# A change to a kernel

A Trainium2 kernel in raw Bass. Each change is traced through the code before it is run; then its result is given, and at the end why.

## The inputs

From the reference program:

~~~python
D_MODEL = 2048
BATCH = 1
SEQ = 256
DEPTH = 1
DEC_BATCH = 8
DEC_SEQ = 8
PAST_LEN = 2048
PAGE_SIZE = 128
SSM_WIDTH = 1024
SSM_GROUP_SIZE = 16
SSM_GROUPS = SSM_WIDTH // SSM_GROUP_SIZE
SSM_STATE = 64
DT_MIN = 0.001
DT_MAX = 0.1
HEAD_DIM = 128
HEADS_PER_GROUP = 4
WINDOWS = (128, 512, 2048)
DILATIONS = (1, 4, 16)
N_DIL_GROUPS = len(WINDOWS)
N_ATTN_HEADS = N_DIL_GROUPS * HEADS_PER_GROUP
QKV_WIDTH = N_ATTN_HEADS * HEAD_DIM
ATTN_OUT_WIDTH = HEADS_PER_GROUP * HEAD_DIM
ATTN_Q_BLOCK = 128
IN_SPLITS = (SSM_WIDTH, SSM_WIDTH + QKV_WIDTH, SSM_WIDTH + 2 * QKV_WIDTH,
             SSM_WIDTH + 3 * QKV_WIDTH, SSM_WIDTH + 3 * QKV_WIDTH + D_MODEL)
IN_WIDTH = SSM_WIDTH + 3 * QKV_WIDTH + 2 * D_MODEL
PEER_HEADS = 8
PEER_N_KEYS = 128
PEER_EXPERTS = PEER_N_KEYS ** 2
PEER_TOPK = 16
PEER_HALF_DIM = 128
PEER_QUERY_DIM = 2 * PEER_HALF_DIM
PEER_TOKEN_BLOCK = 128
DEEPNORM_ALPHA = (2.0 * DEPTH) ** 0.25
DEEPNORM_BETA = (8.0 * DEPTH) ** -0.25
LN_EPS = 1e-5
~~~

The reference program's inputs, by name, type and shape:

~~~text
x_prompt: float32 [1, 256, 2048]
x_sample: float32 [8, 8, 2048]
cache_kv_w128: float32 [8, 128, 2, 4, 128]
cache_kv_w512: float32 [8, 512, 2, 4, 128]
cache_kv_w2048: float32 [8, 2048, 2, 4, 128]
state_ssm: float32 [8, 64, 64, 2]
w_in: float32 [2048, 9728]
ssm_log_dt: float32 [64]
ssm_a_re: float32 [64, 64]
ssm_a_im: float32 [64, 64]
ssm_b_re: float32 [64, 64, 16]
ssm_b_im: float32 [64, 64, 16]
ssm_c_re: float32 [64, 16, 64]
ssm_c_im: float32 [64, 16, 64]
ssm_d: float32 [1024]
ssm_w_glu: float32 [1024, 1024]
w_branch_ssm: float32 [1024, 2048]
w_branch_attn: float32 [512, 2048]
w_out: float32 [2048, 2048]
ln1_g: float32 [2048]
ln1_b: float32 [2048]
peer_w_q: float32 [2048, 2048]
peer_sub_keys_1: float32 [128, 128]
peer_sub_keys_2: float32 [128, 128]
peer_u: float32 [16384, 2048]
peer_v: float32 [16384, 2048]
ln2_g: float32 [2048]
ln2_b: float32 [2048]
~~~

## The kernel

This version passes the check below. Parts that the changes do not touch are left out, as marked.

~~~python
from contextlib import ExitStack, contextmanager
import numpy as np
import concourse.bass as bass
from concourse import mybir
F32 = mybir.dt.float32
I32 = mybir.dt.int32
U32 = mybir.dt.uint32
ALU = mybir.AluOpType
ACT = mybir.ActivationFunctionType
AX = mybir.AxisListType
P = 128
D = 2048
KT = D // P
SEQ = 256
NB, NS = 8, 8
SAMPLE = NB * NS
T = SEQ + SAMPLE
PT = SEQ // P
TOK_TILES = [(0, P), (1, P), (2, SAMPLE)]
WS = 1024
QUADS = WS // P
STILES = 64 * 64 // P
PER_QUAD = STILES // QUADS
NFIN = 1 + NB
HD = 128
NG, NJ = 3, 4
WINDOWS, DILS = (128, 512, 2048), (1, 4, 16)
NHEAD = NG * NJ
QKV_TILES = 3 * NHEAD
CLASSES = (1, 4, NS)
CBLK = sum(CLASSES)
CSLOTS = 2
FAR = 1.0e30
PH, PK, PTOP = 8, 128, 16
EXPERTS = PH * PTOP
TILE_HEADS = (PH, PH, PH // 2)
CHUNK = 4
URING, VRING = 4, 8
ALPHA = 2.0 ** 0.25
EPS = 1e-5
NEG = -3.0e38
ROUND = 1.5 * 2.0 ** 23
TWO_PI_HI = 6.28125
TWO_PI_LO = 2.0 * float(np.pi) - TWO_PI_HI
PI_SAFE = 3.1415925
RING = 4
WSLOT = KT * P
PER_HEAD = 3 * NG
N_PRE = 4
N_SSM = N_PRE + 2 * QUADS
FILL = 8
O_FILL = N_PRE + QUADS
N_X = QUADS + QKV_TILES
N_GLU = N_X + QUADS // 2
N_MERGE = N_GLU + 3 * KT
N_OUT = N_MERGE + KT
N_ALL = N_OUT + KT
assert N_SSM + (NJ - 1) * FILL == N_X
class Chain:
    def __init__(self, eng, sem):
        self.eng, self.sem, self.done, self.base, self.i, self.per = eng, sem, 0, 0, None, 0
    def link(self, ins):
        self.done += 1
        ins.then_inc(self.sem, 1)
        if self.i is None:
            self.eng.wait_ge(self.sem, self.done)
        else:
            self.eng.wait_ge(self.sem, self.i * self.per + self.done)
    @contextmanager
    def loop(self, steps, per):
        base = self.done
        with self.eng.Fori(0, steps) as i:
            self.i, self.per = i, per
            yield i
        assert self.done - base == per, (self.done - base, per)
        self.i, self.done = None, base + steps * per
class Region:
    def __init__(self, arena, lo, hi):
        self.arena, self.at, self.hi = arena, lo, hi
    def take(self, *shape):
        n = int(np.prod(shape))
        lo = self.at
        self.at += n + n % 2
        assert self.at <= self.hi, (self.at, self.hi, shape)
        v = self.arena[:, lo:lo + n]
        if len(shape) > 1:
            c = "abcd"[:len(shape)]
            v = v.rearrange(f"p ({' '.join(c)}) -> p {' '.join(c)}", **dict(zip(c[1:], shape[1:])))
        return v
def spread(ap, dim, n):
    shape = list(ap.shape)
    return ap.unsqueeze(dim).to_broadcast(shape[:dim] + [n] + shape[dim:])
def layer_kernel(nc, A, O):
    with ExitStack() as ctx:
        COLS = 53200
        arena = ctx.enter_context(nc.sbuf_tensor("arena", [P, COLS], F32))
        ps = ctx.enter_context(nc.psum_tensor("ps", [P, 8, 512], F32))
        def sem(name):
            return ctx.enter_context(nc.semaphore(name))
        r = Region(arena, 0, COLS)
        xT = r.take(KT, T)
        ring = r.take(RING, WSLOT)
        ident = r.take(P)
        lo_qkv = r.at
        qkv = r.take(QKV_TILES, T)
        lo_g = r.at
        gT = r.take(QUADS, T)
        lo_a = r.at
        r = Region(arena, lo_a, COLS)
        rot = r.take(2, STILES, SEQ)
        hi_rot = r.at
        mag = r.take(STILES)
        fre = r.take(STILES)
        fim = r.take(STILES)
        h0m = r.take(STILES, 2, NB)
        rotx = r.take(2, 2, T)
        magx = r.take(2, T)
# ... lines 118 to 121 left out
        gw = r.take(2, T)
        hs = r.take(2, 2, T)
        hi_m = r.at
        uq = r.take(T)
        ypre = r.take(T)
        braw = r.take(2, P)
        craw = r.take(2, P)
        bbq = r.take(2, P)
        btq = r.take(2, P)
        ccq = r.take(2, P)
        dskip = r.take(QUADS)
# ... lines 133 to 219 left out
        wsem = [sem(f"weights_{k}") for k in range(RING)]
        used = sem("tile_multiplied")
        evac = sem("tile_evacuated")
# ... lines 223 to 230 left out
        bb_ready, bt_done, bt_ready = sem("b_scaled"), sem("b_transposed"), sem("b_staged")
        cc_ready = sem("c_staged")
        bu_ready, bu_free = sem("bu_ready"), sem("bu_free")
        rotx_ready, magx_ready = sem("rotx_ready"), sem("magx_ready")
        h_ready, y_done, fin_done = sem("h_ready"), sem("y_done"), sem("final_copied")
        ypre_ready, g_ready = sem("ypre_ready"), sem("gelu_ready")
# ... lines 237 to 267 left out
        def hold(eng):
            eng.sem_inc(passed, 1)
        def slot(k):
            return ring[:, k, :].rearrange("p (k m) -> p k m", m=P)
        block = ctx.enter_context(nc.Block())
        @block.sync
        def _(sp):
            def load(k, src, cols=WSLOT):
                sp.dma_start(ring[:, k, 0:cols], src).then_inc(wsem[k], 16)
            def w(n, k=None):
                load(n % RING, A["w"][n])
            for c in range(4):
                sp.dma_start(xT[:, 4 * c:4 * c + 4, :], A["xT"][:, 4 * c:4 * c + 4, :]).then_inc(x_in[c], 16)
                if c == 0:
                    w(0)
# ... lines 283 to 286 left out
                w(n)
            sp.dma_start(braw, A["ssm_b"][0]).then_inc(b_in, 16)
            sp.dma_start(craw, A["ssm_c"][0]).then_inc(c_in, 16)
            with sp.Fori(0, QUADS // 2) as i:
                for k in range(RING):
                    sp.wait_ge(used, i * RING + (k + 1))
                    load(k, A["w"][i * RING + (N_PRE + k)])
                    if k % 2 == 1:
                        q = i * 2 + k // 2
                        sp.wait_ge(bb_ready, q + 1)
                        sp.dma_start(braw, A["ssm_b"][q + 1]).then_inc(b_in, 16)
                        sp.wait_ge(cc_ready, q + 1)
                        sp.dma_start(craw, A["ssm_c"][q + 1]).then_inc(c_in, 16)
            for n in range(N_SSM, N_SSM + RING - 1):
                sp.wait_ge(used, n - RING + 1)
                w(n)
            sp.wait_ge(fin_done, STILES + 2)
            sp.dma_start(O["ssm"], fin).then_inc(stored, 16)
            sp.wait_ge(g_ready, QUADS + 1)
            for dst, name in ((dist, "dist"), (slopes, "slopes")):
                sp.dma_start(dst, A[name]).then_inc(att_in, 16)
            sp.dma_start(dist_c[0:SAMPLE], A["dist_c"]).then_inc(att_in, 16)
            sp.dma_start(dist_n[0:SAMPLE], A["dist_n"]).then_inc(att_in, 16)
            def caches(j, bs, name, buf, sems, used_):
                for b in bs:
                    sp.wait_ge(used_, j * NB + (b + 1))
                    sp.dma_start(buf[:, b % CSLOTS], A[name][j * NB + b]).then_inc(sems[b % CSLOTS], 16)
            def keys(j, *bs):
                caches(j, bs, "k_cache", kc, kcs, k_used)
            def values(j, *bs):
                caches(j, bs, "v_cache", vc, vcs, v_used)
            def fill(j, x):
                sp.wait_ge(used, j * FILL + (N_SSM + x - RING + 1))
                load(x % RING, A["w"][j * FILL + (N_SSM + x)])
            with sp.Fori(0, NJ - 1) as j:
                keys(j, 0, 1)
                values(j, 0, 1)
                fill(j, 3)
                keys(j, 2, 3)
                fill(j, 4)
                keys(j, 4, 5)
                fill(j, 5)
                keys(j, 6, 7)
                fill(j, 6)
                values(j, 2, 3)
                fill(j, 7)
                values(j, 4, 5)
                fill(j, 8)
                values(j, 6, 7)
                fill(j, 9)
                fill(j, 10)
            j = NJ - 1
            keys(j, 0, 1)
            values(j, 0, 1)
            fill(j, 3)
            keys(j, 2, 3, 4, 5)
            fill(j, 4)
            keys(j, 6, 7)
            values(j, 2, 3)
            fill(j, 5)
            values(j, 4, 5)
            fill(j, 6)
            values(j, 6, 7)
            fill(j, 7)
            sp.wait_ge(evac, N_X)
            for j in range(NJ):
                sp.dma_start(O["kv"][:, 2 * NG * j:2 * NG * (j + 1), :],
                             qkv[:, PER_HEAD * j + NG:PER_HEAD * (j + 1), :]).then_inc(stored, 16)
            assert (N_MERGE - N_GLU - RING) % (2 * RING) == RING and 3 * KT % RING == 0
            with sp.Fori(0, (N_MERGE - N_GLU - RING) // RING) as i:
                for k in range(RING):
                    sp.wait_ge(used, i * RING + (N_GLU + k + 1))
                    load(k, A["w"][i * RING + (N_GLU + RING + k)])
            sp.wait_ge(o_ready, NJ + 1)
# ... lines 361 to 386 left out
        def _(pe):
# ... lines 388 to 390 left out
            def matmuls(out, lhs, rhs, n, skip=False):
                for k in range(n):
                    ins = pe.matmul(out, lhs(k), rhs(k), start=(k == 0), stop=(k == n - 1))
                return ins
            def project(k, bank):
                return matmuls(ps[:, bank, 0:T], lambda t: slot(k)[:, t, :], lambda t: xT[:, t, :], KT)
            for n in range(N_PRE):
                pe.wait_ge(wsem[n], 16)
                if n >= 2:
                    pe.wait_ge(evac, n - 1)
                for t in range(KT):
                    if n == 0 and t % 4 == 0:
                        pe.wait_ge(x_in[t // 4], 16)
                    ins = pe.matmul(ps[:, n % 2, 0:T], slot(n)[:, t, :], xT[:, t, :], start=(t == 0), stop=(t == KT - 1))
                ins.then_inc(used, 1)
            def tile(i, k):
                pe.wait_ge(wsem[k], i * 16 + 32)
                pe.wait_ge(evac, i * RING + (N_PRE + k - 1))
                project(k, k % 2).then_inc(used, 1)
            def b_u(i, j):
                pe.wait_ge(bu_free, i * PER_QUAD + (j + 1))
                lo = 32 * j
                for part in range(2):
                    ins = pe.matmul(ps[:, 2 + 2 * (j % 2) + part, 0:T], btq[lo:lo + 32, part, :],
                                    uq[lo:lo + 32, :], start=True, stop=True)
                ins.then_inc(bu_ready, 1)
            def c_h(i, j):
                lo = 32 * j
                pe.wait_ge(h_ready, i * PER_QUAD + (j + 3))
                for part in range(2):
                    ins = pe.matmul(ps[lo:lo + 32, 6, 0:T], ccq[:, part, lo:lo + 32], hs[:, j % 2, part, :],
                                    start=(part == 0), stop=(part == 1))
                ins.then_inc(y_done, 1)
            with pe.Fori(0, QUADS // 2) as i:
                for k in (0, 2):
                    q = i * 2 + k // 2
                    tile(i, k)
                    pe.wait_ge(bb_ready, q + 1)
                    pe.wait_ge(bt_ready, q + 1)
                    for part in range(2):
                        ins = pe.transpose(ps[:, 7, part * P:part * P + P], bbq[:, part, :], ident)
                    ins.then_inc(bt_done, 1)
                    pe.wait_ge(bt_ready, q + 2)
                    pe.wait_ge(evac, q * 2 + (N_PRE + 1))
                    b_u(q, 0)
                    b_u(q, 1)
                    tile(i, k + 1)
                    pe.wait_ge(cc_ready, q + 1)
                    pe.wait_ge(ypre_ready, q + 1)
                    c_h(q, 0)
                    b_u(q, 2)
                    c_h(q, 1)
                    b_u(q, 3)
                    c_h(q, 2)
                    c_h(q, 3)
            def heads_tile(j, f):
                pe.wait_ge(wsem[f % RING], j * (16 * FILL // RING) + 16 * ((N_SSM + f) // RING + 1))
                pe.wait_ge(evac, j * FILL + (N_SSM + f))
                project(f % RING, 7).then_inc(used, 1)
            def gate_tile(j, m):
                k = (N_X + m // 2) % RING
                if m % 2 == 0:
                    pe.wait_ge(wsem[k], 16 * ((N_X + m // 2) // RING + 1))
                if m == 0:
                    pe.wait_ge(g_ready, QUADS + 1)
                    pe.wait_ge(evac, N_X)
                else:
                    pe.wait_ge(sig_ready, m)
                s = slot(k)[:, (m % 2) * QUADS:(m % 2 + 1) * QUADS, :]
                matmuls(ps[:, 7, 0:T], lambda t: s[:, t, :], lambda t: gT[:, t, :],
                        QUADS).then_inc(used if m % 2 else glu_done, 1)
# ... lines 462 to 545 left out
                    if b % 2 == 1:
                        between(j, NB // 2 + b // 2)
            with pe.Fori(0, NJ - 1) as j:
                attention(j, heads_tile)
            attention(NJ - 1, gate_tile)
            def merge_tile(i, k):
                p = 4 * (k % 2)
                def at(t):
                    n = 3 * k + t
                    pe.wait_ge(wsem[n % RING], i * (3 * 16) + 16 * (N_GLU // RING + n // RING + 1))
                    return slot(n % RING)
                s = at(0)
                pe.wait_ge(merged, i * 4 + (k + 1))
                matmuls(ps[:, p, 0:T], lambda t: s[:, t, :], lambda t: xT[:, t, :], KT).then_inc(used, 1)
                s = at(1)
                matmuls(ps[:, p + 1, 0:T], lambda t: s[:, t, :], lambda t: xT[:, t, :], KT).then_inc(used, 1)
                s = at(2)
                matmuls(ps[:, p + 2, 0:T], lambda t: s[:, t, :], lambda t: so[:, t, :], QUADS)
                matmuls(ps[:, p + 3, 0:T], lambda t: s[:, QUADS + t, :], lambda t: qkv[:, PER_HEAD * t, :],
                        NJ).then_inc(used, 1)
# ... lines 566 to 599 left out
            def subkey_scores(i, k):
                p = k % 2
                pe.wait_ge(qh_ready, i * RING + (k + 3))
                pe.wait_ge(sx_ready, i * RING + (k + 1))
                for a, rows in TOK_TILES:
                    ins = pe.matmul(ps[0:rows, 2 + p, a * PK:(a + 1) * PK], qh[:, p, a * P:a * P + rows],
                                    k12[:, p, :], start=(a == 0), stop=(a == 2), skip_group_check=True)
                ins.then_inc(psc_done, 1)
# ... lines 608 to 641 left out
        def _(act):
# ... lines 643 to 651 left out
            def evacuate(dst, bank):
                act.activation(dst, ps[:, bank, 0:T], ACT.Copy).then_inc(evac, 1)
            for n in range(N_PRE):
                act.wait_ge(used, n + 1)
                evacuate(qkv[:, n, :], n % 2)
            def mag_row(i, j):
                act.wait_ge(h_ready, i * PER_QUAD + (j + 1))
                hold(act)
                act.activation(magx[:, j % 2, :], mask, ACT.Copy,
                               scale=mag[:, bass.ds(i * PER_QUAD + j, 1)]).then_inc(magx_ready, 1)
            act.wait_ge(su_act, 1)
            with act.Fori(0, QUADS // 2) as i:
                for k in (0, 2):
                    q = i * 2 + k // 2
                    act.wait_ge(used, q * 2 + (N_PRE + 1))
                    act.wait_ge(bu_ready, q * PER_QUAD + 1)
                    act.wait_ge(ypre_ready, q + 1)
                    evacuate(uq, 0)
                    mag_row(q, 0)
                    mag_row(q, 1)
                    act.wait_ge(bt_done, q + 2)
                    act.activation(btq, ps[:, 7, 0:2 * P].rearrange("p (a b) -> p a b", a=2),
                                   ACT.Copy).then_inc(bt_ready, 1)
                    act.wait_ge(c_in, q * 16 + 16)
                    act.wait_ge(y_done, q * PER_QUAD + 2)
                    act.activation(ccq[:, 0, :], craw[:, 0, :], ACT.Copy)
                    act.activation(ccq[:, 1, :], craw[:, 1, :], ACT.Copy, scale=-1.0).then_inc(cc_ready, 1)
                    act.wait_ge(used, q * 2 + (N_PRE + 2))
                    hold(act)
                    evacuate(qkv[:, i * 2 + (N_PRE + k // 2), :], 1)
                    mag_row(q, 2)
                    mag_row(q, 3)
                    act.wait_ge(ypre_ready, q + 2)
                    hold(act)
                    act.activation(gT[:, i * 2 + k // 2, :], ypre, ACT.Gelu_apprx_tanh).then_inc(g_ready, 1)
            def heads_tile(j, f):
                act.wait_ge(used, j * FILL + (N_SSM + f + 1))
                hold(act)
                evacuate(qkv[:, j * FILL + (O_FILL + f), :], 7)
            def gate_tile(j, m):
                if m % 2 == 0:
                    act.wait_ge(glu_done, m // 2 + 1)
                else:
                    act.wait_ge(used, N_X + m // 2 + 1)
                if m >= 2:
                    act.wait_ge(so_ready, m - 1)
                act.activation(sig[:, m % 2, :], ps[:, 7, 0:T], ACT.Sigmoid).then_inc(sig_ready, 1)
            def attention(j, between):
                act.wait_ge(evac, j * PER_HEAD + (2 * PER_HEAD - 1))
                act.wait_ge(k_used, j * NB + 2)
                hold(act)
                act.activation(qs, qkv[:, bass.ds(j * PER_HEAD, NG), :], ACT.Copy, scale=HD ** -0.5).then_inc(qs_ready, 1)
                act.wait_ge(vt_done, j + 2)
                act.activation(vtok.rearrange("p a g d -> p a (g d)"), ps[:, 0:PT, 0:NG * P], ACT.Copy)
                act.activation(vnew[0:SAMPLE], ps[0:SAMPLE, 2, 0:NG * P].rearrange("p (g d) -> p g d", g=NG),
                               ACT.Copy).then_inc(vt_ready, 1)
                def exp(w, s, rows):
                    act.wait_ge(mx, j * 3 + (w + 1))
                    act.activation(s, s, ACT.Exp, bias=st[0:rows, w, 0:1], accum_out=st[0:rows, w, 1:2]).then_inc(ex, 1)
                exp(0, s0, P)
                exp(1, s1, P)
                for f in range(3):
                    between(j, f)
                exp(2, scn[0:SAMPLE], SAMPLE)
                between(j, 3)
                act.wait_ge(pt_done, j * 3 + 2)
                act.activation(pt0, ps[:, 3, 0:NG * P].rearrange("p (g d) -> p g d", g=NG), ACT.Copy).then_inc(pt_ready, 1)
                act.wait_ge(pt_done, j * 3 + 3)
                act.activation(pt1[:, 0:4, :], ps[:, 4, :].rearrange("p (g d) -> p g d", g=4), ACT.Copy)
                act.activation(pt1[:, 4:6, :], ps[:, 2, 0:2 * P].rearrange("p (g d) -> p g d", g=2),
                               ACT.Copy).then_inc(pt_ready, 1)
                act.wait_ge(pt_done, j * 3 + 4)
                blocks_ = ps[:, 1, 0:2 * NG * SAMPLE].rearrange("p (g d) -> p g d", g=2 * NG)
                act.activation(ptc, blocks_[:, 0:NG, :], ACT.Copy)
                act.activation(ptn[0:SAMPLE], blocks_[0:SAMPLE, NG:2 * NG, :], ACT.Copy).then_inc(pt_ready, 1)
                for f in range(4, FILL):
                    between(j, f)
                act.wait_ge(v_used, j * NB + (NB + 2))
                hold(act)
                act.activation(qkv[:, bass.ds(j * PER_HEAD, 1), :], ps[:, 0:1, 0:T], ACT.Copy).then_inc(o_ready, 1)
            with act.Fori(0, NJ - 1) as j:
                attention(j, heads_tile)
            attention(NJ - 1, gate_tile)
            with act.Fori(0, KT // 4) as i:
                for k in range(4):
                    act.wait_ge(used, i * 12 + (N_GLU + 3 * k + 2))
                    act.wait_ge(merged, i * 4 + (k + 1))
                    b0 = 4 * (k % 2)
# ... lines 740 to 767 left out
            def gate_exp(a):
                act.wait_ge(gd_ready, a + 1)
                g = gate[:, a, 0:TILE_HEADS[a] * PTOP]
                act.activation(g, g, ACT.Exp).then_inc(ge_ready, 1)
            def chunk_gelu(a, h, c):
                act.wait_ge(u_used, h * PTOP + (a * EXPERTS + CHUNK * (c + 1) + URING))
                act.activation(gel[:, c % 2, :], act_[:, c % 2, :],
                               ACT.Gelu_apprx_tanh).then_inc(gelu_ready, 1)
            def norm_sqrt(a, rows):
                act.wait_ge(l2_sq, a + 1)
                act.activation(lnr[0:rows, 1:2], lnr[0:rows, 0:1], ACT.Sqrt).then_inc(rs_ready, 1)
# ... lines 779 to 791 left out
        def _(pool):
# ... lines 793 to 795 left out
            def rotation(i, j):
                pool.wait_ge(h_ready, i * PER_QUAD + (j + 1))
                hold(pool)
                s = i * PER_QUAD + j
                dst = rotx[:, j % 2]
                pool.tensor_copy(dst[:, :, 0:SEQ], rot[:, :, s, :])
                pool.tensor_copy(dst[:, :, SEQ:T].rearrange("p c (b l) -> p c b l", b=NB),
                                 spread(rot[:, :, s, 0:NS], 2, NB)).then_inc(rotx_ready, 1)
            def keep_final(i, j):
                pool.wait_ge(h_ready, i * PER_QUAD + (j + 3))
                hold(pool)
                pool.tensor_copy(fin[:, i * PER_QUAD + j], hs[:, j % 2, :, SEQ - 1:T:NS]).then_inc(fin_done, 1)
            with pool.Fori(0, QUADS) as i:
# ... lines 809 to 815 left out
                keep_final(i, 3)
            pool.wait_ge(fin_done, STILES + 2)
            chain.link(pool.memset(arena[:, lo_qz:hi_qz], 0.0))
            with pool.Fori(0, NJ) as j:
                pool.wait_ge(evac, j * PER_HEAD + (2 * PER_HEAD - 1))
                pool.wait_ge(vt_done, j + 1)
                hold(pool)
                pool.tensor_copy(vs, qkv[:, bass.ds(j * PER_HEAD + 2 * NG, NG), :]).then_inc(vs_ready, 1)
                pool.wait_ge(qs_ready, j + 1)
                pool.wait_ge(k_used, j * NB + 2)
# ... lines 826 to 834 left out
            def gather(table, half, s, buf, used_, sems, h, n):
                pool.wait_ge(used_, h * PTOP + (n + 1))
                hold(pool)
                off = bass.IndirectOffsetOnAxis(half[:, n % 8:n % 8 + 1], 0)
                pool.indirect_dma_start(buf[s], None, A[table], off).then_inc(sems[s], 16)
# ... lines 840 to 851 left out
        def _(dve):
# ... lines 853 to 857 left out
            TT, TS, STT = dve.tensor_tensor, dve.tensor_scalar, dve.scalar_tensor_tensor
# ... lines 859 to 865 left out
            link(TS(s_r, s_r, PI_SAFE, -PI_SAFE, ALU.min, ALU.max))
            link(STT(s_p, s_r, -1.0, s_r, ALU.mult, ALU.max))
            TS(s_p, s_p, -1.0, float(np.pi) / 2, ALU.mult, ALU.add).then_inc(su_arg, 1)
            link(TT(s_den, s_are, s_are, ALU.mult))
            link(TT(s_q, s_aim, s_aim, ALU.mult))
            link(TT(s_den, s_den, s_q, ALU.add))
            link(dve.reciprocal(s_den, s_den))
# ... lines 873 to 903 left out
            def states(i, j):
                p = j % 2
                s = i * PER_QUAD + j
                bu = ps[:, 2 + 2 * p:4 + 2 * p, 0:T]
                cos, sin = spread(rotx[:, p, 0, :], 1, 2), spread(rotx[:, p, 1, :], 1, 2)
                dve.wait_ge(bu_ready, i * PER_QUAD + (j + 2))
                dve.wait_ge(rotx_ready, i * PER_QUAD + (j + 1))
                dve.wait_ge(h_ready, i * PER_QUAD + (j + 2))
                TT(m1, bu, cos, ALU.mult)
                TT(m2, bu, sin, ALU.mult).then_inc(bu_free, 1)
                dve.wait_ge(bu_free, i * PER_QUAD + (j + 3))
                TT(gw[:, 0, :], m1[:, 0, :], m2[:, 1, :], ALU.add)
                link(TT(gw[:, 1, :], m1[:, 1, :], m2[:, 0, :], ALU.subtract))
                starts = gw[:, :, SEQ:T:NS]
                link(TT(starts, starts, h0m[:, s], ALU.add))
                dve.wait_ge(magx_ready, i * PER_QUAD + (j + 1))
                for c in range(2):
                    ins = dve.tensor_tensor_scan(m1[:, c, :], magx[:, p, :], gw[:, c, :], 0.0, ALU.mult, ALU.add)
                link(ins)
                TT(m2, m1, cos, ALU.mult)
                link(TT(gw, m1, sin, ALU.mult))
                dve.wait_ge(y_done, i * PER_QUAD + (j + 1))
                dve.wait_ge(fin_done, i * PER_QUAD + (j + 1))
                TT(hs[:, p, 0, :], m2[:, 0, :], gw[:, 1, :], ALU.subtract)
                TT(hs[:, p, 1, :], m2[:, 1, :], gw[:, 0, :], ALU.add).then_inc(h_ready, 1)
            def quad_states(i, q):
                quad = bass.ds(q * PER_QUAD, PER_QUAD)
                br = braw.rearrange("p c (j k) -> p c j k", j=PER_QUAD)
                t1 = m1[:, :, 0:P].rearrange("p c (j k) -> p c j k", j=PER_QUAD)
                t2 = m2[:, :, 0:P].rearrange("p c (j k) -> p c j k", j=PER_QUAD)
                dve.wait_ge(b_in, q * 16 + 16)
                dve.wait_ge(h_ready, q * PER_QUAD + 2)
                TT(t1, br, spread(spread(fre[:, quad], 2, 32), 1, 2), ALU.mult)
                link(TT(t2, br, spread(spread(fim[:, quad], 2, 32), 1, 2), ALU.mult))
                dve.wait_ge(bt_done, q + 1)
                TT(bbq[:, 0, :], m1[:, 0, 0:P], m2[:, 1, 0:P], ALU.subtract)
                TT(bbq[:, 1, :], m1[:, 1, 0:P], m2[:, 0, 0:P], ALU.add).then_inc(bb_ready, 1)
                dve.wait_ge(bb_ready, q + 1)
                for j in range(PER_QUAD):
                    states(q, j)
                dve.wait_ge(y_done, q * PER_QUAD + (PER_QUAD + 2))
                dve.wait_ge(g_ready, q + 1)
                STT(ypre, uq, dskip[:, bass.ds(q, 1)], ps[:, 6, 0:T], ALU.mult, ALU.add).then_inc(ypre_ready, 1)
            with chain.loop(QUADS // 2, 2 * (1 + 4 * PER_QUAD)) as i:
                quad_states(i, i * 2)
                quad_states(i, i * 2 + 1)
            dve.wait_ge(att_in, 4 * 16)
            def gate_product(m):
                dve.wait_ge(sig_ready, m + 1)
                TT(so[:, m, :], gT[:, m, :], sig[:, m % 2, :], ALU.mult).then_inc(so_ready, 1)
            def attention(j, products):
                link(dve.tensor_copy(nsl, slopes[:, j, :]))
                def negative_max(w, s, rows):
                    dve.tensor_reduce(st[0:rows, w, 0:1], s, AX.XY if len(s.shape) == 3 else AX.X, ALU.max,
                                      negate=True).then_inc(mx, 1)
                def normalise(w, s, rows):
                    dve.wait_ge(ex, j * 3 + (w + 1))
                    link(dve.reciprocal(st[0:rows, w, 2:3], st[0:rows, w, 1:2]))
                    TS(s, s, st[0:rows, w, 2:3], None, ALU.mult).then_inc(p_ready, 1)
                dve.wait_ge(sc0_done, j + 1)
                dve.wait_ge(pt_done, j * 3 + 1)
                for g in range(NG):
                    ins = STT(s0[:, g, :], dist[:, g, P:SEQ], nsl[:, g:g + 1], ps[:, 3, g * P:(g + 1) * P],
                              ALU.mult, ALU.add)
                link(ins)
                negative_max(0, s0, P)
                dve.wait_ge(sc1_done, j + 1)
                for g in range(NG):
                    ins = STT(s1[:, g, :], dist[:, g, :], nsl[:, g:g + 1],
                              ps[:, 4 + g // 2, (g % 2) * SEQ:(g % 2 + 1) * SEQ], ALU.mult, ALU.add)
                link(ins)
                negative_max(1, s1, P)
                normalise(0, s0, P)
                normalise(1, s1, P)
                for m in products[:3]:
                    gate_product(m)
                dve.wait_ge(k_used, j * NB + (NB + 2))
                R = SAMPLE
                for g in range(NG):
                    STT(sc[0:R, g, :], dist_c[0:R, g, :], nsl[0:R, g:g + 1], ps[0:R, 6, g * P:(g + 1) * P],
                        ALU.mult, ALU.add)
                    ins = STT(sn[0:R, g, :], dist_n[0:R, g, :], nsl[0:R, g:g + 1], ps[0:R, 5, SEQ + g * R:SEQ + (g + 1) * R],
                              ALU.mult, ALU.add)
                link(ins)
                negative_max(2, scn[0:R], R)
                for m in products[3:4]:
                    gate_product(m)
                normalise(2, scn[0:R], R)
                for m in products[4:]:
                    gate_product(m)
# ... lines 994 to 1062 left out
            TOPK_LINKS = 14
            def gates(a):
                dve.sem_inc(gd_ready, 1)
                dve.wait_ge(ge_ready, a + 1)
                heads = TILE_HEADS[a]
                gv = gate[:, a, 0:heads * PTOP].rearrange("p (h k) -> p h k", h=heads)
                gs = gsum[:, 0:heads]
                link(dve.tensor_reduce(gs, gv, AX.X, ALU.add))
                link(dve.reciprocal(gs, gs))
                link(TT(gv, gv, spread(gs, 2, PTOP), ALU.mult))
# ... lines 1073 to 1076 left out
            CHUNKS = PTOP // CHUNK
            def dot(a, h, c, k):
                dve.wait_ge(usem[k], h * (16 * CHUNKS) + 16 * (a * (EXPERTS // URING) + c + 1))
                dve.tensor_tensor_reduce(ub[k], ub[k], htok[:, a, :], 1.0, 0.0, ALU.mult,
                                         ALU.add, act_[:, c % 2, k:k + 1]).then_inc(u_used, 1)
            def weights(a, h, c):
                dve.wait_ge(gelu_ready, h * CHUNKS + (a * (EXPERTS // CHUNK) + c + 1))
                link(TT(wgt[:, c % 2, :], gel[:, c % 2, :], gate[:, a, bass.ds(h * PTOP + c * CHUNK, CHUNK)],
                        ALU.mult))
            def diagonal(a, h, c, k):
                dve.wait_ge(v_used2, h * PTOP + (a * EXPERTS + c * CHUNK + k + 1 + VRING - CHUNK))
                n = P if a < PT else SAMPLE
                TS(diag[:, k, 0:n], (ident if a < PT else pairs)[:, 0:n], wgt[:, c % 2, k:k + 1], None,
                   ALU.mult).then_inc(dg_ready, 1)
# ... lines 1091 to 1103 left out
            def second_norm(a, rows):
                R = slice(0, rows)
# ... lines 1106 to 1145 left out
def tiles_of(w, k, n):
    K, N = w.shape
    assert K == k * P
    return np.ascontiguousarray(w.reshape(k, P, N // n, n).transpose(2, 1, 0, 3))
def constants():
# ... lines 1151 to 1170 left out
    return {
        "ident": np.eye(P, dtype=f), "ones": np.full((P, P), 1.0 / D, f), "mask": mask.astype(f),
        "iota": np.tile(np.arange(PTOP, dtype=f), (P, 1)),
        "slopes": np.tile(slopes.reshape(NG, NJ).T.astype(f)[None], (P, 1, 1)),
        "dist": dist.astype(f), "dist_c": dist_c.astype(f), "dist_n": dist_n.astype(f),
    }
def lay_out(x):
# ... lines 1178 to 1181 left out
    u, heads, gs, ga = w[:QUADS], w[QUADS:QUADS + QKV_TILES], w[N_X:N_X + KT], w[N_X + KT:]
    heads = heads.reshape(3, NG, NJ, *heads.shape[1:]).swapaxes(1, 2).swapaxes(0, 1)
    heads = heads.reshape(QKV_TILES, *heads.shape[3:])
    order = list(heads[:N_PRE])
    for q in range(QUADS):
        order += [u[q], heads[N_PRE + q]]
    order += list(heads[O_FILL:])
    glu = tiles_of(x["ssm_w_glu"], QUADS, P).reshape(QUADS // 2, 2, P, QUADS * P).swapaxes(1, 2)
    bs, ba = tiles_of(x["w_branch_ssm"], QUADS, P), tiles_of(x["w_branch_attn"], NJ, P)
# ... lines 1191 to 1196 left out
    def states(a):
        return np.moveaxis(a.reshape(STILES, P, *a.shape[2:]), 1, 0)
# ... lines 1199 to 1202 left out
    def blocks(re, im):
        both = np.stack([re, im], axis=2).reshape(QUADS, PER_QUAD, 2, 64, 2, 16)
        o = np.zeros((QUADS + 1, 2, 64, 2, PER_QUAD, 2, 16), np.float32)
        for half in range(2):
            o[:QUADS, half, :, :, :, half] = both[:, :, half].transpose(0, 2, 3, 1, 4)
        return o.reshape(QUADS + 1, P, 2, P)
# ... lines 1209 to 1218 left out
    out["ln2"] = np.stack([np.tile(x["ln2_g"], (P, 1)), np.tile(x["ln2_b"], (P, 1))])
# ... lines 1220 to 1222 left out
OUTS = {"y": (T, D), "kv": (P, 2 * NHEAD, T), "ssm": (P, STILES, 2, NFIN)}
def kernel(**inputs):
# ... lines 1225 to 1228 left out
    A = {k: nc.dram_tensor(f"in_{k}", v.shape, F32, kind="ExternalInput").ap() for k, v in arrays.items()}
    O = {k: nc.dram_tensor(f"out_{k}", s, F32, kind="ExternalOutput").ap() for k, s in OUTS.items()}
# ... lines 1231 to 1239 left out
~~~

## The check

Each version is built for the chip and then run in the instruction-level simulator with its race detector on. The run must end, and the outputs must be finite and agree with the reference within bounds. A version can fail by a data race, a semaphore race, a deadlock, NaN or inf, wrong values, a read of memory that it has not written, or a refusal by the build. The simulator fills memory that was never written with NaN and refuses most reads of bytes that still belong to an earlier tile. The race detector takes semaphore waits and drains, with what follows from them, as order. Queue order serves between TensorE's matmuls and transposes, except in the row-tile case below; on another engine it does not order a compute instruction's write after an earlier compute instruction's read, whatever the distance. It also counts as data races, when nothing orders them, two engines on one PSUM bank and 32-partition quadrant, reads included; two matmuls from different row tiles of one tiling mode into one bank and quadrant; and two Pool instructions in which different Q7 cores both read or both write the same 16 partitions, the cores being counted from each operand's start partition. A wait on an engine's compute instruction covers its earlier compute instructions. Most reads of SBUF or PSUM bytes last written under another tensor's name are refused, padding included.

## Change 1, to the kernel above

~~~diff
--- before.py
+++ after.py
@@ -46,10 +46,11 @@
 RING = 4
 WSLOT = KT * P
 PER_HEAD = 3 * NG
-N_PRE = 4
-N_SSM = N_PRE + 2 * QUADS
-FILL = 8
-O_FILL = N_PRE + QUADS
+N_PRE = 8
+N_SSM = N_PRE + 3 * QUADS
+BODY = 4
+FILL = 4
+O_FILL = N_PRE + 2 * QUADS
 N_X = QUADS + QKV_TILES
 N_GLU = N_X + QUADS // 2
 N_MERGE = N_GLU + 3 * KT
@@ -110,8 +111,8 @@
         rot = r.take(2, STILES, SEQ)
         hi_rot = r.at
         mag = r.take(STILES)
-        fre = r.take(STILES)
-        fim = r.take(STILES)
+        fre_z, fim_z = (r.take(STILES + PER_QUAD) for _ in range(2))
+        fre, fim = fre_z[:, 0:STILES], fim_z[:, 0:STILES]
         h0m = r.take(STILES, 2, NB)
         rotx = r.take(2, 2, T)
         magx = r.take(2, T)
@@ -122,7 +123,7 @@
         gw = r.take(2, T)
         hs = r.take(2, 2, T)
         hi_m = r.at
-        uq = r.take(T)
+        uq = r.take(2, T)
         ypre = r.take(T)
         braw = r.take(2, P)
         craw = r.take(2, P)
@@ -287,14 +288,18 @@
                 w(n)
             sp.dma_start(braw, A["ssm_b"][0]).then_inc(b_in, 16)
             sp.dma_start(craw, A["ssm_c"][0]).then_inc(c_in, 16)
-            with sp.Fori(0, QUADS // 2) as i:
-                for k in range(RING):
-                    sp.wait_ge(used, i * RING + (k + 1))
-                    load(k, A["w"][i * RING + (N_PRE + k)])
-                    if k % 2 == 1:
-                        q = i * 2 + k // 2
+            for n in range(RING, N_PRE):
+                sp.wait_ge(used, n - RING + 1)
+                w(n)
+            with sp.Fori(0, QUADS // BODY) as i:
+                for k in range(3 * BODY):
+                    q = i * BODY + k // 3
+                    if k % 3 == 0:
                         sp.wait_ge(bb_ready, q + 1)
                         sp.dma_start(braw, A["ssm_b"][q + 1]).then_inc(b_in, 16)
+                    sp.wait_ge(used, i * (3 * BODY) + (N_PRE - RING + k + 1))
+                    load(k % RING, A["w"][i * (3 * BODY) + (N_PRE + k)])
+                    if k % 3 == 2:
                         sp.wait_ge(cc_ready, q + 1)
                         sp.dma_start(craw, A["ssm_c"][q + 1]).then_inc(c_in, 16)
             for n in range(N_SSM, N_SSM + RING - 1):
@@ -318,36 +323,19 @@
             def fill(j, x):
                 sp.wait_ge(used, j * FILL + (N_SSM + x - RING + 1))
                 load(x % RING, A["w"][j * FILL + (N_SSM + x)])
-            with sp.Fori(0, NJ - 1) as j:
+            with sp.Fori(0, NJ) as j:
                 keys(j, 0, 1)
                 values(j, 0, 1)
                 fill(j, 3)
-                keys(j, 2, 3)
+                keys(j, 2, 3, 4, 5)
                 fill(j, 4)
-                keys(j, 4, 5)
+                keys(j, 6, 7)
+                values(j, 2, 3)
                 fill(j, 5)
-                keys(j, 6, 7)
+                values(j, 4, 5)
                 fill(j, 6)
-                values(j, 2, 3)
-                fill(j, 7)
-                values(j, 4, 5)
-                fill(j, 8)
                 values(j, 6, 7)
-                fill(j, 9)
-                fill(j, 10)
-            j = NJ - 1
-            keys(j, 0, 1)
-            values(j, 0, 1)
-            fill(j, 3)
-            keys(j, 2, 3, 4, 5)
-            fill(j, 4)
-            keys(j, 6, 7)
-            values(j, 2, 3)
-            fill(j, 5)
-            values(j, 4, 5)
-            fill(j, 6)
-            values(j, 6, 7)
-            fill(j, 7)
+            fill(NJ - 1, 7)
             sp.wait_ge(evac, N_X)
             for j in range(NJ):
                 sp.dma_start(O["kv"][:, 2 * NG * j:2 * NG * (j + 1), :],
@@ -395,58 +383,69 @@
             def project(k, bank):
                 return matmuls(ps[:, bank, 0:T], lambda t: slot(k)[:, t, :], lambda t: xT[:, t, :], KT)
             for n in range(N_PRE):
-                pe.wait_ge(wsem[n], 16)
+                pe.wait_ge(wsem[n % RING], 16 * (n // RING + 1))
                 if n >= 2:
                     pe.wait_ge(evac, n - 1)
                 for t in range(KT):
                     if n == 0 and t % 4 == 0:
                         pe.wait_ge(x_in[t // 4], 16)
-                    ins = pe.matmul(ps[:, n % 2, 0:T], slot(n)[:, t, :], xT[:, t, :], start=(t == 0), stop=(t == KT - 1))
+                    ins = pe.matmul(ps[:, n % 2, 0:T], slot(n % RING)[:, t, :], xT[:, t, :], start=(t == 0),
+                                    stop=(t == KT - 1))
                 ins.then_inc(used, 1)
             def tile(i, k):
-                pe.wait_ge(wsem[k], i * 16 + 32)
-                pe.wait_ge(evac, i * RING + (N_PRE + k - 1))
-                project(k, k % 2).then_inc(used, 1)
-            def b_u(i, j):
-                pe.wait_ge(bu_free, i * PER_QUAD + (j + 1))
+                pe.wait_ge(wsem[k % RING], i * (3 * BODY // RING * 16) + 16 * ((N_PRE + k) // RING + 1))
+                pe.wait_ge(evac, i * (3 * BODY) + (N_PRE + k - 1))
+                project(k % RING, k % 2).then_inc(used, 1)
+            def b_transposed(q):
+                pe.wait_ge(bb_ready, q + 1)
+                pe.wait_ge(bt_ready, q + 1)
+                for part in range(2):
+                    ins = pe.transpose(ps[:, 7, part * P:part * P + P], bbq[:, part, :], ident)
+                ins.then_inc(bt_done, 1)
+            def b_u(q, j, u):
+                pe.wait_ge(bu_free, q * PER_QUAD + (j + 1))
                 lo = 32 * j
                 for part in range(2):
                     ins = pe.matmul(ps[:, 2 + 2 * (j % 2) + part, 0:T], btq[lo:lo + 32, part, :],
-                                    uq[lo:lo + 32, :], start=True, stop=True)
+                                    u[lo:lo + 32, :], start=True, stop=True)
                 ins.then_inc(bu_ready, 1)
-            def c_h(i, j):
+            def c_h(q, j):
                 lo = 32 * j
-                pe.wait_ge(h_ready, i * PER_QUAD + (j + 3))
+                pe.wait_ge(h_ready, q * PER_QUAD + (j + 3))
                 for part in range(2):
                     ins = pe.matmul(ps[lo:lo + 32, 6, 0:T], ccq[:, part, lo:lo + 32], hs[:, j % 2, part, :],
                                     start=(part == 0), stop=(part == 1))
                 ins.then_inc(y_done, 1)
-            with pe.Fori(0, QUADS // 2) as i:
-                for k in (0, 2):
-                    q = i * 2 + k // 2
-                    tile(i, k)
-                    pe.wait_ge(bb_ready, q + 1)
-                    pe.wait_ge(bt_ready, q + 1)
-                    for part in range(2):
-                        ins = pe.transpose(ps[:, 7, part * P:part * P + P], bbq[:, part, :], ident)
-                    ins.then_inc(bt_done, 1)
+            b_transposed(0)
+            with pe.Fori(0, QUADS // BODY) as i:
+                tile(i, 0)
+                for k in range(BODY):
+                    q = i * BODY + k
+                    u = uq[:, k % 2]
                     pe.wait_ge(bt_ready, q + 2)
-                    pe.wait_ge(evac, q * 2 + (N_PRE + 1))
-                    b_u(q, 0)
-                    b_u(q, 1)
-                    tile(i, k + 1)
+                    pe.wait_ge(evac, q * 3 + (N_PRE + 1))
+                    b_u(q, 0, u)
+                    b_u(q, 1, u)
+                    tile(i, 3 * k + 1)
                     pe.wait_ge(cc_ready, q + 1)
                     pe.wait_ge(ypre_ready, q + 1)
                     c_h(q, 0)
-                    b_u(q, 2)
+                    b_u(q, 2, u)
                     c_h(q, 1)
-                    b_u(q, 3)
+                    b_u(q, 3, u)
+                    tile(i, 3 * k + 2)
                     c_h(q, 2)
+                    b_transposed(q + 1)
+                    if k < BODY - 1:
+                        tile(i, 3 * k + 3)
                     c_h(q, 3)
             def heads_tile(j, f):
                 pe.wait_ge(wsem[f % RING], j * (16 * FILL // RING) + 16 * ((N_SSM + f) // RING + 1))
                 pe.wait_ge(evac, j * FILL + (N_SSM + f))
                 project(f % RING, 7).then_inc(used, 1)
+            def fill_tile(j, x):
+                if x % 2 == 1:
+                    heads_tile(j, x // 2)
             def gate_tile(j, m):
                 k = (N_X + m // 2) % RING
                 if m % 2 == 0:
@@ -546,7 +545,7 @@
                     if b % 2 == 1:
                         between(j, NB // 2 + b // 2)
             with pe.Fori(0, NJ - 1) as j:
-                attention(j, heads_tile)
+                attention(j, fill_tile)
             attention(NJ - 1, gate_tile)
             def merge_tile(i, k):
                 p = 4 * (k % 2)
@@ -659,35 +658,49 @@
                 hold(act)
                 act.activation(magx[:, j % 2, :], mask, ACT.Copy,
                                scale=mag[:, bass.ds(i * PER_QUAD + j, 1)]).then_inc(magx_ready, 1)
+            def stage_b(q):
+                act.wait_ge(bt_done, q + 2)
+                act.wait_ge(bu_ready, q * PER_QUAD + 1)
+                act.activation(btq, ps[:, 7, 0:2 * P].rearrange("p (a b) -> p a b", a=2),
+                               ACT.Copy).then_inc(bt_ready, 1)
+            def stage_u(q, k):
+                act.wait_ge(used, q * 3 + (N_PRE + 1))
+                act.wait_ge(ypre_ready, q + (0 if k else 1))
+                hold(act)
+                evacuate(uq[:, k % 2], 3 * k % 2)
+            def stage_head(i, q, k, x):
+                act.wait_ge(used, q * 3 + (N_PRE + x + 2))
+                hold(act)
+                evacuate(qkv[:, i * (2 * BODY) + (N_PRE + 2 * k + x), :], (3 * k + 1 + x) % 2)
             act.wait_ge(su_act, 1)
-            with act.Fori(0, QUADS // 2) as i:
-                for k in (0, 2):
-                    q = i * 2 + k // 2
-                    act.wait_ge(used, q * 2 + (N_PRE + 1))
-                    act.wait_ge(bu_ready, q * PER_QUAD + 1)
-                    act.wait_ge(ypre_ready, q + 1)
-                    evacuate(uq, 0)
+            stage_b(0)
+            with act.Fori(0, QUADS // BODY) as i:
+                stage_u(i * BODY, 0)
+                for k in range(BODY):
+                    q = i * BODY + k
                     mag_row(q, 0)
                     mag_row(q, 1)
-                    act.wait_ge(bt_done, q + 2)
-                    act.activation(btq, ps[:, 7, 0:2 * P].rearrange("p (a b) -> p a b", a=2),
-                                   ACT.Copy).then_inc(bt_ready, 1)
                     act.wait_ge(c_in, q * 16 + 16)
                     act.wait_ge(y_done, q * PER_QUAD + 2)
                     act.activation(ccq[:, 0, :], craw[:, 0, :], ACT.Copy)
                     act.activation(ccq[:, 1, :], craw[:, 1, :], ACT.Copy, scale=-1.0).then_inc(cc_ready, 1)
-                    act.wait_ge(used, q * 2 + (N_PRE + 2))
-                    hold(act)
-                    evacuate(qkv[:, i * 2 + (N_PRE + k // 2), :], 1)
+                    stage_head(i, q, k, 0)
                     mag_row(q, 2)
                     mag_row(q, 3)
+                    stage_head(i, q, k, 1)
+                    stage_b(q + 1)
+                    if k < BODY - 1:
+                        stage_u(q + 1, k + 1)
                     act.wait_ge(ypre_ready, q + 2)
                     hold(act)
-                    act.activation(gT[:, i * 2 + k // 2, :], ypre, ACT.Gelu_apprx_tanh).then_inc(g_ready, 1)
+                    act.activation(gT[:, i * BODY + k, :], ypre, ACT.Gelu_apprx_tanh).then_inc(g_ready, 1)
             def heads_tile(j, f):
                 act.wait_ge(used, j * FILL + (N_SSM + f + 1))
                 hold(act)
                 evacuate(qkv[:, j * FILL + (O_FILL + f), :], 7)
+            def fill_tile(j, x):
+                if x % 2 == 1:
+                    heads_tile(j, x // 2)
             def gate_tile(j, m):
                 if m % 2 == 0:
                     act.wait_ge(glu_done, m // 2 + 1)
@@ -697,7 +710,7 @@
                     act.wait_ge(so_ready, m - 1)
                 act.activation(sig[:, m % 2, :], ps[:, 7, 0:T], ACT.Sigmoid).then_inc(sig_ready, 1)
             def attention(j, between):
-                act.wait_ge(evac, j * PER_HEAD + (2 * PER_HEAD - 1))
+                act.wait_ge(evac, j * FILL + N_SSM)
                 act.wait_ge(k_used, j * NB + 2)
                 hold(act)
                 act.activation(qs, qkv[:, bass.ds(j * PER_HEAD, NG), :], ACT.Copy, scale=HD ** -0.5).then_inc(qs_ready, 1)
@@ -730,7 +743,7 @@
                 hold(act)
                 act.activation(qkv[:, bass.ds(j * PER_HEAD, 1), :], ps[:, 0:1, 0:T], ACT.Copy).then_inc(o_ready, 1)
             with act.Fori(0, NJ - 1) as j:
-                attention(j, heads_tile)
+                attention(j, fill_tile)
             attention(NJ - 1, gate_tile)
             with act.Fori(0, KT // 4) as i:
                 for k in range(4):
@@ -817,7 +830,7 @@
             pool.wait_ge(fin_done, STILES + 2)
             chain.link(pool.memset(arena[:, lo_qz:hi_qz], 0.0))
             with pool.Fori(0, NJ) as j:
-                pool.wait_ge(evac, j * PER_HEAD + (2 * PER_HEAD - 1))
+                pool.wait_ge(evac, j * FILL + N_SSM)
                 pool.wait_ge(vt_done, j + 1)
                 hold(pool)
                 pool.tensor_copy(vs, qkv[:, bass.ds(j * PER_HEAD + 2 * NG, NG), :]).then_inc(vs_ready, 1)
@@ -866,6 +879,8 @@
             link(TS(s_r, s_r, PI_SAFE, -PI_SAFE, ALU.min, ALU.max))
             link(STT(s_p, s_r, -1.0, s_r, ALU.mult, ALU.max))
             TS(s_p, s_p, -1.0, float(np.pi) / 2, ALU.mult, ALU.add).then_inc(su_arg, 1)
+            dve.memset(fre_z[:, STILES:], 0.0)
+            dve.memset(fim_z[:, STILES:], 0.0)
             link(TT(s_den, s_are, s_are, ALU.mult))
             link(TT(s_q, s_aim, s_aim, ALU.mult))
             link(TT(s_den, s_den, s_q, ALU.add))
@@ -926,27 +941,31 @@
                 dve.wait_ge(fin_done, i * PER_QUAD + (j + 1))
                 TT(hs[:, p, 0, :], m2[:, 0, :], gw[:, 1, :], ALU.subtract)
                 TT(hs[:, p, 1, :], m2[:, 1, :], gw[:, 0, :], ALU.add).then_inc(h_ready, 1)
-            def quad_states(i, q):
+            def scale_b(q):
                 quad = bass.ds(q * PER_QUAD, PER_QUAD)
                 br = braw.rearrange("p c (j k) -> p c j k", j=PER_QUAD)
                 t1 = m1[:, :, 0:P].rearrange("p c (j k) -> p c j k", j=PER_QUAD)
                 t2 = m2[:, :, 0:P].rearrange("p c (j k) -> p c j k", j=PER_QUAD)
                 dve.wait_ge(b_in, q * 16 + 16)
-                dve.wait_ge(h_ready, q * PER_QUAD + 2)
-                TT(t1, br, spread(spread(fre[:, quad], 2, 32), 1, 2), ALU.mult)
-                link(TT(t2, br, spread(spread(fim[:, quad], 2, 32), 1, 2), ALU.mult))
+                TT(t1, br, spread(spread(fre_z[:, quad], 2, 32), 1, 2), ALU.mult)
+                link(TT(t2, br, spread(spread(fim_z[:, quad], 2, 32), 1, 2), ALU.mult))
                 dve.wait_ge(bt_done, q + 1)
                 TT(bbq[:, 0, :], m1[:, 0, 0:P], m2[:, 1, 0:P], ALU.subtract)
                 TT(bbq[:, 1, :], m1[:, 1, 0:P], m2[:, 0, 0:P], ALU.add).then_inc(bb_ready, 1)
                 dve.wait_ge(bb_ready, q + 1)
-                for j in range(PER_QUAD):
-                    states(q, j)
-                dve.wait_ge(y_done, q * PER_QUAD + (PER_QUAD + 2))
-                dve.wait_ge(g_ready, q + 1)
-                STT(ypre, uq, dskip[:, bass.ds(q, 1)], ps[:, 6, 0:T], ALU.mult, ALU.add).then_inc(ypre_ready, 1)
-            with chain.loop(QUADS // 2, 2 * (1 + 4 * PER_QUAD)) as i:
-                quad_states(i, i * 2)
-                quad_states(i, i * 2 + 1)
+            scale_b(0)
+            with chain.loop(QUADS // BODY, BODY * (1 + 4 * PER_QUAD)) as i:
+                for k in range(BODY):
+                    q = i * BODY + k
+                    for j in range(PER_QUAD - 1):
+                        states(q, j)
+                    dve.wait_ge(h_ready, q * PER_QUAD + (PER_QUAD + 1))
+                    scale_b(q + 1)
+                    states(q, PER_QUAD - 1)
+                    dve.wait_ge(y_done, q * PER_QUAD + (PER_QUAD + 2))
+                    dve.wait_ge(g_ready, q + 1)
+                    STT(ypre, uq[:, k % 2], dskip[:, bass.ds(q, 1)], ps[:, 6, 0:T], ALU.mult,
+                        ALU.add).then_inc(ypre_ready, 1)
             dve.wait_ge(att_in, 4 * 16)
             def gate_product(m):
                 dve.wait_ge(sig_ready, m + 1)
@@ -1184,7 +1203,7 @@
     heads = heads.reshape(QKV_TILES, *heads.shape[3:])
     order = list(heads[:N_PRE])
     for q in range(QUADS):
-        order += [u[q], heads[N_PRE + q]]
+        order += [u[q], heads[N_PRE + 2 * q], heads[N_PRE + 2 * q + 1]]
     order += list(heads[O_FILL:])
     glu = tiles_of(x["ssm_w_glu"], QUADS, P).reshape(QUADS // 2, 2, P, QUADS * P).swapaxes(1, 2)
     bs, ba = tiles_of(x["w_branch_ssm"], QUADS, P), tiles_of(x["w_branch_attn"], NJ, P)
~~~

### Trace

1. The diff in order.
- Constants: N_PRE 8, N_SSM 32, BODY 4, FILL 4, O_FILL 24.
- `fre_z`/`fim_z` padded to 36 columns. `uq` doubled.
- SP: loads 4..7 added; SSM loop of 12 loads; attention loop of four fills.
- PE: pre-loop to 8 tiles, `b_transposed` moved ahead a quad, three `tile` calls per quad on banks 0/1, `fill_tile` on odd x.
- ACT: `stage_b`, `stage_u`, `stage_head`, new `evac` threshold.
- Pool: same `evac` threshold.
- DVE: two memsets, `scale_b(q+1)` between states 2 and 3, chain count changed.
- `lay_out`: two heads per quad.

2. Constants. QUADS = 8, QKV_TILES = 36, N_X = 44. The assert gives 32 + 3*4 = 44. Heads: 8 + 16 + 12 = 36. `order` places heads 8+2q and 9+2q after u[q]; ACT writes `i * (2 * BODY) + (N_PRE + 2 * k + x)`, which is 8+2q+x. Fill weight 32+4j+f goes to qkv 24+4j+f. Both match.

3. Space. To lo_a: 5120+8192+128+11520+2560 = 27520. Then rot gives 43904; mag, fre_z and fim_z 44008; h0m 44520; rotx and magx 46440. Lines 118 to 121 are left out; m1, m2, mask and fin (640+640+320+576) would give 48616. gw and hs give 50536; uq 51176; ypre 51496; five pairs 52776; dskip 52784. The limit is 53200, or 1664 bytes per partition free, if the hidden lines hold just those four. The growth is 328 columns.

4. Weight ring. Pre-tile n waits `wsem[n % RING]` at 16 or 32; SP loads n = 4 after used ≥ 1. Loop load k=0 is tile 8 and waits used ≥ 5, so tile 4 has finished. `tile(0,0)` waits wsem[0] ≥ 48: tiles 0, 4, 8. Each iteration adds 12/4*16 = 48. At i=1, k=11 (tile 31): 48+16*(19//4+1) = 128, eight loads of slot 3. The line `for` above the first `w(n)` is left out; its bound cannot be tested.

5. Banks 0/1. Tile n waits evac ≥ n-1, so tile n-2 is evacuated. k=0: 7; last, 12+8+11-1 = 30. ACT evacuates 3k, 3k+1, 3k+2 in order, banks `3 * k % 2` and `(3 * k + 1 + x) % 2`, used waits n+1. Twelve is even, so parity survives iterations.

6. Is there a cycle around the early B staging? The thresholds imply starting values 2 for h_ready, bu_free, y_done, and 1 for bu_ready, bt_done, bt_ready, ypre_ready, g_ready. For q=0: DVE finishes states 0, 1, 2. PE supplies b_u(0..3) before `tile(i, 3 * k + 2)`, which needs evac ≥ 9, the u tile. ACT supplies magx rows 2 and 3 before stage_head x=1. DVE then runs scale_b(1): b_in ≥ 32, which SP issues at bb_ready ≥ 1; bt_done ≥ 2 from b_transposed(0). PE b_transposed(1) waits bb_ready ≥ 2 and bt_ready ≥ 2, both reachable. ACT stage_b(1) waits bt_done ≥ 3 and bu_ready ≥ 5, all b_u of quad 0. `tile(i, 3)` needs evac 10 (stage_head x=0) and weight 11, for which SP waits cc_ready 1, bb_ready 2, used 8. No wait points back.

7. At k=3 ACT does gelu before the next stage_u, waiting ypre_ready q+2. That needs c_h(q,3), which PE issues before the next `tile(i, 0)`. It closes. The last b load is ssm_b[8], the ninth, b_in 144, which scale_b(8) awaits. `blocks` gives QUADS + 1 zeroed entries.

8. Overwrites. scale_b(q+1) writes m1/m2 after h_ready ≥ 4q+5, which is states(q,2). States 3 writes them after the wait on bb_ready q+2. bbq waits bt_done of the previous transpose; btq waits all b_u. uq[k%2] at quad q: stage_u waits ypre_ready ≥ q, so the reader of quad q-2 is done, and bu_ready (4q+1) covers PE's readers. ypre waits g_ready ≥ q+1. All are semaphore orders.

9. Padding. scale_b(8) reads fre_z columns 32..35. `dve.memset(fre_z[:, STILES:], 0.0)` writes them and the following `link` covers them. Zero times zero is finite. The removed h_ready ≥ 2 wait for q=0 matters only if it ordered the hidden end of the DVE setup; lines 873 to 903 are left out.

10. Chain. States has four links and scale_b one: 4*(1+16) = 68, the argument `BODY * (1 + 4 * PER_QUAD)`. scale_b(0) links outside the loop, in plain counts.

11. Row tiles. b_u(q,2) and b_u(q+1,0) use one bank from different row groups. The bu_free waits (4q+3, 4q+5) put DVE's read between them. The PSUM page of the Trainium skill says different row tiles may not hit one bank together; these do not.

12. SSM to attention. The 32nd evacuation now follows mag_row(7,3), so c_h(7,3) no longer implies that bank 1 was read; stage_b(8) also reads bank 7 later. Could attention overwrite them? Pool waits evac ≥ 32 before vs, and PE's V transposes likely read vs after vs_ready. ACT's qs copy follows stage_b(8) in the same queue, and a wait on it covers the earlier instruction. The PE waits themselves are in left-out lines. SP's dist loads wait g_ready ≥ 9, after stage_b(8). Pool's memset of lo_qz waits only fin_done, so it is unordered with stage_b(8)'s write of btq; where lo_qz lies is not printed, though it already had to avoid uq, ypre and ccq.

13. Heads in attention. At evac 32, 36, 40, 44 the heads present are 24, 28, 32, 36; needed are 9, 18, 27, 36. Fills write 24..27, 28..31, 32..35 while the attention reads 0..8, 9..17, 18..26. Disjoint.

14. Attention SP order. Fill (0,3) waits used ≥ 32, fill (0,4) ≥ 33, the tile at x=1; (0,5) and (0,6) match x=3 and x=5. Gate tiles also increment used only on odd m, so the sequence agrees with `gate_tile` for j=3. wsem[0] ≥ 144 is nine loads. The end is fill(3,7), weight 51; the merge loop starts at 52.

15. ACT now evacuates qkv tiles 4..7 before `su_act`. Any setup scratch under those columns would collide; scratch placement is left out, and nothing printed places it there.

16. Forecast: the counts and orders in the printed lines hold. The riskiest new access is scale_b(q+1) reusing m1/m2 mid-quad, closed by `dve.wait_ge(h_ready, q * PER_QUAD + (PER_QUAD + 1))`. The residual risk is in hidden scratch placement and the hidden first load loop. A pass is expected.

Verdict before the run: it passes the check (chance of passing: 79 in 100).

### Result

The version deadlocked.

~~~text
DeadlockException: Deadlock detected!
simulate(): machine quiescent with 40 timeline(s) still parked — deadlock:
  Core 0: ACT waits for an instruction of its own.
  The program has branches, so an instruction said to be still to come may never run.
  Core 0: ACT is stuck at I-7622 (FusedRegOps, just before kernel.py:716): tile_evacuated (S
~~~

## Trying a fix

The message says ACT waits on `tile_evacuated` just before line 716, the `qs` copy, for an increment of its own: `act.wait_ge(evac, j * FILL + N_SSM)`. Iteration 0 asks for 32, and 8 + 24 evacuations supply them. ACT then calls `between` for 0, 1, 2, 3 and `range(4, FILL)`. The change set `FILL` to 4, so that range is empty. `fill_tile` acts on odd x only, so evac ends at 34, while iteration 1 asks for 36. PE still calls `NB // 2 + b // 2`, which is 4 to 7. The message is cut at "(S" and gives no count. ACT must visit all eight places. Widening its range to `NB` follows PE and also restores gate tiles 4 to 7 in the last attention; `FILL` stays the number of heads.

~~~diff
--- before.py
+++ after.py
@@ -738,5 +738,5 @@
                 act.activation(ptc, blocks_[:, 0:NG, :], ACT.Copy)
                 act.activation(ptn[0:SAMPLE], blocks_[0:SAMPLE, NG:2 * NG, :], ACT.Copy).then_inc(pt_ready, 1)
-                for f in range(4, FILL):
+                for f in range(4, NB):
                     between(j, f)
                 act.wait_ge(v_used, j * NB + (NB + 2))
~~~

With x = 5 and 7 visited, each of the first three iterations adds four evacuations, giving 36, 40 and 44, and the last supplies all eight sigmoids. The calls stand where they stood when `FILL` was 8, so no new order arises. A left-out use of `FILL` as a count of places, hidden scratch under the early evacuations, or a race around `btq` could still show. A pass is the likelier result. Chance of passing: 77 in 100.

The patched version passed the check.

The run confirms the whole repair: ACT's loop was the only hunk, and the check passes with it. It does not show which left-out lines might depend on `FILL`, and the patched version was not run on a chip. The patch cures the fault, because the missing evacuations and sigmoids are now issued. It gives up no overlap and no part of the change, and the printed lines show no other place to mend.

## Why change 1 failed

The rule comes from the code: a wait above every count that its semaphore can reach never ends, and where only the waiting engine increments the semaphore, as ACT alone increments `evac` in the printed lines, no other engine can supply the missing count. Before the change `FILL` was 8, equal to `NB`, so one name served both as the number of fill tiles and as the bound on ACT's calls of `between`. That equality kept ACT in step with PE. A chip would hang too (not run), since the Trainium skill's page on debugging hangs names unsatisfiable semaphore waits as a cause.

The trace in hindsight. Step 13 went wrong. It wrote "At evac 32, 36, 40, 44 the heads present are 24, 28, 32, 36", taking for granted that ACT evacuates four tiles in each attention because `FILL` is 4. It did not count the calls. Its sentence "Fills write 24..27, 28..31, 32..35" is false of change 1: ACT evacuates only tiles 24 and 25 in iteration 0 and then stops at the wait for 36. The line `for f in range(4, FILL):` stands in the printed kernel outside the diff, and no step visited it.

Step 14 traced the fills against `used` and compared them with PE's calls, but never with ACT's. Its agreement of SP's fills with PE's `gate_tile` for j=3 holds as a comparison of those two engines, but it does not show that the last attention ends: PE waits `sig_ready` at m up to 7, while ACT would produce only m=0 to 3. Step 16's "the counts and orders in the printed lines hold" therefore does not stand. Its two residual risks, hidden scratch placement and the first load loop, did not show in the patched version's run.

To carry over. When a change gives a constant a new value or meaning, find each unchanged use of it, loop bounds above all, and count the increments that each engine really issues per trip against the next trip's wait.
